# A change to a kernel

A Trainium2 kernel in Tile for eight cores. Each change is traced through the code before it is run; then its result is given, and at the end why.

## The inputs

From the reference program:

~~~python
D_MODEL = 1024
BATCH = 1
SEQ = 512
DEPTH = 1
CHUNK = 64
HEAD_DIM = 64
N_BRANCH = 4
BRANCH_WIDTH = D_MODEL // N_BRANCH
CONV_WIDTH = 3
SC_WIDTH = BRANCH_WIDTH
SB_HEADS = BRANCH_WIDTH // HEAD_DIM
SB_WIDTH = SB_HEADS * HEAD_DIM
SB_BLOCK = 128
RW_HEADS = BRANCH_WIDTH // HEAD_DIM
RW_WIDTH = RW_HEADS * HEAD_DIM
RW_DECAY_LORA = 64
RW_A_LORA = 64
RW_GATE_LORA = 128
RW_GN_EPS = 64e-5
RW_DECAY_SCALE = math.exp(-0.5)
SG_GROUPS = 4
SG_WIDTH = BRANCH_WIDTH
SG_GROUP_WIDTH = SG_WIDTH // SG_GROUPS
SG_CHUNK = 128
D_FF = ((8 * D_MODEL // 3 + 127) // 128) * 128
RMS_EPS = 1e-6
LN_EPS = 1e-5
SC_OFF = 0
SB_OFF = SC_OFF + 3 * SC_WIDTH
RW_OFF = SB_OFF + 3 * SB_WIDTH
RW_COLS = 3 * RW_WIDTH + RW_DECAY_LORA + RW_A_LORA + RW_GATE_LORA
SG_OFF = RW_OFF + RW_COLS
GATE_OFF = SG_OFF + 2 * SG_WIDTH
IN_COLS = GATE_OFF + N_BRANCH * D_MODEL
kernel_name = "hybrid_gated_parallel_streaming_encoder"
~~~

The reference program's inputs, by name, type and shape, before any split over the cores:

~~~text
x: bfloat16 [1, 512, 1024]
mix_norm_g: bfloat16 [1, 1024]
w_in: bfloat16 [1, 1024, 7168]
gate_b: bfloat16 [1, 4096]
sc_conv_w: bfloat16 [1, 3, 256]
sc_out: bfloat16 [1, 256, 1024]
sb_out: bfloat16 [1, 256, 1024]
rw_mu: bfloat16 [1, 1024]
rw_w0: bfloat16 [1, 256]
rw_w2: bfloat16 [1, 64, 256]
rw_a0: bfloat16 [1, 256]
rw_a2: bfloat16 [1, 64, 256]
rw_g2: bfloat16 [1, 128, 256]
rw_k_k: bfloat16 [1, 256]
rw_k_a: bfloat16 [1, 256]
rw_r_k: bfloat16 [1, 4, 64]
rw_gn_g: bfloat16 [1, 256]
rw_gn_b: bfloat16 [1, 256]
rw_out: bfloat16 [1, 256, 1024]
sg_ln_g: bfloat16 [1, 256]
sg_ln_b: bfloat16 [1, 256]
sg_w: bfloat16 [1, 4, 128, 128]
sg_b: bfloat16 [1, 4, 128]
sg_out: bfloat16 [1, 256, 1024]
w_o: bfloat16 [1, 1024, 1024]
ffn_norm_g: bfloat16 [1, 1024]
w_up: bfloat16 [1, 1024, 5632]
ffn_conv_w: bfloat16 [1, 3, 5632]
w_down: bfloat16 [1, 2816, 1024]
final_norm_g: bfloat16 [1024]
~~~

## The kernel

This version passes the check below. Parts that the changes do not touch are left out, as marked.

~~~python
from concourse import mybir
import concourse.bass as bass
import numpy as np
import ml_dtypes
AF = mybir.ActivationFunctionType
ALU = mybir.AluOpType
BF = mybir.dt.bfloat16
F32 = mybir.dt.float32
I32 = mybir.dt.int32
G8 = [list(range(8))]
def input_shard_spec():
    hd = ("core_a", "core_b")
    return {
        "rw_w0": (None, hd), "rw_a0": (None, hd), "rw_k_k": (None, hd), "rw_k_a": (None, hd),
        "rw_gn_g": (None, hd), "rw_gn_b": (None, hd), "rw_r_k": (None, hd, None),
        "sc_conv_w": (None, None, hd), "rw_w2": (None, None, hd), "rw_a2": (None, None, hd),
        "rw_g2": (None, None, hd), "sc_out": (None, None, hd), "sb_out": (None, None, hd),
        "rw_out": (None, None, hd), "sg_out": (None, None, hd),
    }
def _consts():
    p = np.arange(128)[:, None]
    a = p % 64
# ... lines 23 to 60 left out
def kernel(tc, ins, outs):
# ... lines 62 to 69 left out
    V, A, P, T, SP = nc.vector, nc.scalar, nc.gpsimd, nc.tensor, nc.sync
# ... lines 71 to 75 left out
    with tc.sbuf_pool(name="sb", bufs=1) as pool:
        MAIN = ("w_o", "w_u", "w_d", "evA", "evB", "evD", "evK", "evV", "evS", "evM", "mt", "gfn", "gfin", "xr",
                "pf", "wsc", "wsg", "wsb", "wrw", "hT", "cb", "cf", "cI", "nhalf", "dmy")
        XS = ("xt0", "xt1", "xh", "jk", "xn0", "xn1", "xnh")
        YS = ("aT", "ath", "akp", "acr", "aat", "gth", "mg0", "mg1", "mg2", "mg3", "mga1", "mga3")
# ... lines 81 to 86 left out
        def tl(shape, dt, name, tag=None, bufs=1):
            if not late[0] and any(name.startswith(m) for m in MAIN):
                p_ = pool
            elif name in XS:
                p_ = poolX
            elif name in YS:
                p_ = poolY[0]
            else:
                p_ = cur[0]
            if tag is None:
                return p_.tile(shape, dt, name=name)
            return p_.tile(shape, dt, name=name, tag=tag, bufs=bufs)
        xt = [tl([128, 1024], BF, f"xt{i}") for i in range(2)]
        xh = tl([2, 1024], BF, "xh")
        p128 = tl([10, 128], BF, "p128")
        p64 = tl([7, 64], BF, "p64")
        p64b = tl([6, 64], BF, "p64b")
        pgb = tl([4, 256], BF, "pgb")
        flg = tl([128, 1], F32, "flg")
        cI = tl([128, 128], BF, "cI")
        cb = tl([128, cb_np.shape[1] - 128], BF, "cb")
        cf = tl([128, 448], F32, "cf")
        nhalf = tl([128, 4], F32, "nhalf")
        V.memset(nhalf[:], -0.5)
        dmy0 = tl([128, 1], F32, "dmy0")
        A.activation(dmy0[:], nhalf[:, 0:1], AF.Tanh)
        A.dma_start(out=p128[2:10, :], in_=ins["mix_norm_g"][0].rearrange("(r c) -> r c", c=128))
        A.dma_start(out=cI[:], in_=cb_t[:, 0:128])
        A.dma_start(out=p128[0:2, :], in_=ins["rw_mu"][0, 768:1024].rearrange("(r c) -> r c", c=128))
        for n_, r_ in (("rw_w0", 3), ("rw_a0", 4), ("rw_k_k", 5), ("rw_k_a", 6)):
            P.dma_start(out=p64[r_:r_ + 1, :], in_=ins[n_][:, :])
        for i in range(2):
            SP.dma_start(out=xt[i][:], in_=ins["x"][0, bass.ds(s * 256 + i * 128, 128), :])
        SP.dma_start(out=xh[:], in_=ins["x"][0, bass.ds(s * 254, 2), :])
        SP.dma_start(out=p64[0:3, :], in_=ins["rw_mu"][0, 0:768].rearrange("(g c) -> g c", g=3)[:, bass.ds(h * 64, 64)])
        def C(k):
            o, n = off[k]
            return cI[:] if k == "ident" else cb[:, o - 128:o - 128 + n]
# ... lines 125 to 131 left out
        def ld64(dst, base, g):
            SP.dma_start(out=dst[:, :, g, :], in_=wv[:, :, bass.ds(base + g * 256 + h * 64, 64)])
# ... lines 134 to 155 left out
        w_g = tl([128, 8, 4, 256], BF, "w_g")
        def ld_g(b_):
            SP.dma_start(out=w_g[:, :, b_, :], in_=wv[:, :, bass.ds(3072 + b_ * 1024 + h * 256, 256)])
        ld_g(0)
        mneg = tl([128, 1024], BF, "mneg")
# ... lines 161 to 194 left out
        for hf in range(2):
# ... lines 196 to 198 left out
        def bulk_load(out_, in_):
            d = SP.dma_start(out=out_, in_=in_)
            if len(bulk) >= 3:
                tc.add_manual_dep(d.ins, bulk[-3].ins.name,
                                  mybir.DependencyInfo(mybir.DependencyClass.Sync, mybir.DependencyReason.DATA), reason="pace")
            bulk.append(d)
        w_o = tl([128, 8, 1024], BF, "w_o")
# ... lines 206 to 215 left out
        def load_wd(m_):
            w_ = 128 if m_ < 2 else 96
            t_ = tl([w_, 8, 1024], BF, f"w_d{m_}")
            for q_ in range(8):
                bulk_load(t_[:, q_, :], wdv[m_ * 128:m_ * 128 + w_, q_, :])
            w_d.append(t_)
# ... lines 222 to 230 left out
        evM = tl([128, 8, 128], BF, "evM")
        mt = tl([128, 8, 2, 64], BF, "mt")
        P.memset(mt[:], 0.0)
        psctx = tc.psum_pool(name="ps", bufs=1)
        pp = psctx.__enter__()
        def pst(shape, dt, tag, bufs):
            return pp.tile(shape, dt, tag=tag, bufs=bufs, name=tag)
        ET = mybir.EngineType
# ... lines 239 to 248 left out
        def small_params():
            V.tensor_scalar(out=om128[:], in0=q128[:, 0:2], scalar1=-1.0, scalar2=1.0, op0=ALU.mult, op1=ALU.add)
            V.tensor_scalar(out=om64[:], in0=q64[:, 0:3], scalar1=-1.0, scalar2=1.0, op0=ALU.mult, op1=ALU.add)
            V.tensor_scalar(out=hwa[:], in0=q64[:, 3:5], scalar1=0.5, scalar2=None, op0=ALU.mult)
            V.tensor_scalar(out=hka[:, 0:1], in0=q64[:, 6:7], scalar1=0.5, scalar2=None, op0=ALU.mult)
            V.tensor_scalar(out=hka[:, 1:2], in0=q64[:, 6:7], scalar1=-0.5, scalar2=1.0, op0=ALU.mult, op1=ALU.add)
        hgb = tl([128, 8], F32, "hgb")
        def late_params():
            prb = pst([128, 6], BF, "tp", 1)
            T.transpose(prb[0:64, :], p64b[:], ident[0:6, 0:6])
            T.transpose(prb[64:128, :], p64b[:], ident[0:6, 0:6])
            V.tensor_copy(q64[:, 7:13], prb[:])
            pgt = pst([128, 2, 4], BF, "tp", 1)
            for j_ in range(2):
                T.transpose(pgt[:, j_, :], pgb[:, j_ * 128:j_ * 128 + 128], ident[0:4, 0:4])
            V.tensor_scalar(out=hgb[:].rearrange("p (b j) -> p j b", j=2), in0=pgt[:], scalar1=0.5, scalar2=None, op0=ALU.mult)
        def rsq_pool(dst, src, add, n):
            np_ = src.shape[0]
            t_ = cur[0].tile([128, 4], F32, name="rt", tag="rt", bufs=2)
            P.tensor_scalar(out=t_[0:np_, 0:n], in0=src, scalar1=1.0, scalar2=float(add), op0=ALU.mult, op1=ALU.add)
            P.tensor_tensor(out=dst, in0=t_[0:np_, 0:n], in1=nhalf[0:np_, 0:n], op=ALU.pow)
# ... lines 270 to 273 left out
        def junk():
            return tl([128, 1024], BF, "jk", "jk", 2)
        V.scalar_tensor_tensor(out=junk()[:], in0=xt[0][:], scalar=1.0, in1=xt[0][:], op0=ALU.mult, op1=ALU.mult, accum_out=ss[0][:])
        A.activation(junk()[:], xt[1][:], AF.Square, accum_out=ss[1][:])
        A.activation(junk()[0:2, :], xh[:], AF.Square, accum_out=ss[2][0:2, :])
        pwm = pst([128, 512], F32, "pj", 2)
        def warm(n, w, src):
            for _ in range(n):
                T.matmul(pwm[:, 0:src.shape[-1]], lhsT=w, rhs=src, start=True, stop=True)
        warm(4, xt[0][:, 0:128], xt[0][:, 0:512])
        T.transpose(pr[:, 0:10], p128[:], ident[0:10, 0:10])
        T.transpose(pr[0:64, 10:17], p64[:], ident[0:7, 0:7])
        T.transpose(pr[64:128, 10:17], p64[:], ident[0:7, 0:7])
        warm(6, xt[1][:, 0:128], xt[1][:, 0:512])
        xn = [tl([128, 1024], BF, f"xn{i}") for i in range(2)]
        xnh = tl([2, 1024], BF, "xnh")
        for i in range(2):
            rsq_pool(rs[i][:], ss[i][:], EPS1, 1)
        rsq_pool(rs[2][0:2, :], ss[2][0:2, :], EPS1, 1)
        P.tensor_scalar(out=rs[2][0:2, :], in0=rs[2][0:2, :], scalar1=flg[0:2, :], scalar2=None, op0=ALU.mult)
        V.tensor_scalar(out=xn[0][:], in0=xt[0][:], scalar1=rs[0][:], scalar2=None, op0=ALU.mult)
        V.tensor_scalar(out=g32[:], in0=pr[:, 2:10], scalar1=32.0, scalar2=None, op0=ALU.mult)
        V.tensor_copy(q128[:, 0:2], pr[:, 0:2])
        V.tensor_copy(q64[:, 0:7], pr[:, 10:17])
        V.tensor_scalar(out=xn[1][:], in0=xt[1][:], scalar1=rs[1][:], scalar2=None, op0=ALU.mult)
        ph = pst([128, 8, 2], BF, "tp", 1)
        pts = []
        for i in range(2):
            pt = pst([128, 8, 128], BF, "rw", 2)
            for k in range(8):
                T.transpose(pt[:, k, :], xn[i][:, k * 128:k * 128 + 128], ident)
            pts.append(pt)
        for i in range(2):
            pt = pts[i]
            c0 = 2 + 128 * i
            for k in range(3):
                A.activation(hT[:, k, c0:c0 + 128], pt[:, k, :], AF.Copy, scale=g32[:, k:k + 1])
            V.tensor_tensor(out=hT[:, 3:8, c0:c0 + 128], in0=pt[:, 3:8, :],
                            in1=g32[:, 3:8].unsqueeze(2).to_broadcast([128, 5, 128]), op=ALU.mult)
# ... lines 313 to 316 left out
        V.tensor_tensor(out=hT[:, :, 0:2], in0=ph[:], in1=g32[:].unsqueeze(2).to_broadcast([128, 8, 2]), op=ALU.mult)
# ... lines 318 to 321 left out
        def proj128(w, col, c0, n, tag, bufs):
            ps = pst([128, n], F32, tag, bufs)
            for k in range(8):
                T.matmul(ps[:], lhsT=w[:, k, col:col + 128], rhs=hT[:, k, c0:c0 + n], start=(k == 0), stop=(k == 7))
            return ps
        def projPC(w, g, c0, n, tag, bufs):
            ps = pst([128, n], F32, tag, bufs)
            for k in range(8):
                for j in range(2):
                    T.matmul(ps[64 * j:64 * j + 64, :], lhsT=w[:, k, g, :], rhs=hT[:, k, c0 + 128 * j:c0 + 128 * j + n],
                             start=(k == 0), stop=(k == 7))
            return ps
# ... lines 334 to 336 left out
        def lerp_a(ps, n, om, name):
            t1 = tl([128, n], F32, name + "t", "lt%d" % n, 2)
            A.activation(t1[:], ps[:, 1:n + 1], AF.Copy, scale=om)
            return t1
        def lerp_b(ps, t1, n, mu, dt, name):
            z = tl([128, n], dt, name)
            V.scalar_tensor_tensor(out=z[:], in0=ps[:, 0:n], scalar=mu, in1=t1[:], op0=ALU.mult, op1=ALU.add)
            return z
        def v2(t):
            return t[:].rearrange("p (a b) -> p a b", a=2)
        def q4(fn):
            for i in range(2):
                for j in range(2):
                    fn(i, slice(64 * j, 64 * j + 64))
        def bc2(ap, n=64):
            return ap.unsqueeze(1).to_broadcast([128, 2, n])
        st_ = {}
        def proj_half(ps, w, g, c0, n, hf):
            for k in range(4 * hf, 4 * hf + 4):
                for j in range(2):
                    T.matmul(ps[64 * j:64 * j + 64, :], lhsT=w[:, k, g, :], rhs=hT[:, k, c0 + 128 * j:c0 + 128 * j + n],
                             start=(k == 0), stop=(k == 7))
        def mm8(ps, lf, rf, hf):
            for k in range(4 * hf, 4 * hf + 4):
                T.matmul(ps[:], lhsT=lf(k), rhs=rf(k), start=(k == 0), stop=(k == 7))
        def branch_a():
            ps_c = pst([128, 130], F32, "pj", 2)
            proj_half(ps_c, w_a, 1, 0, 130, 0)
            yield
            proj_half(ps_c, w_a, 1, 0, 130, 1)
            yield
            cs = tl([128, 130], F32, "cs")
            A.copy(cs[:], ps_c[:])
            ps_x = pst([128, 130], F32, "pj", 2)
            proj_half(ps_x, w_a, 2, 0, 130, 0)
            yield
            proj_half(ps_x, w_a, 2, 0, 130, 1)
            yield
            cx = tl([128, 130], F32, "cx")
            V.tensor_tensor(out=cx[:], in0=ps_x[:], in1=cs[:], op=ALU.mult)
            ps_b = pst([128, 130], F32, "tp", 1)
            proj_half(ps_b, w_a, 0, 0, 130, 0)
            yield
            proj_half(ps_b, w_a, 0, 0, 130, 1)
            ca = tl([128, 128], F32, "ca")
            P.tensor_scalar(out=ca[:], in0=cx[:, 2:130], scalar1=q64[:, 12:13], scalar2=None, op0=ALU.mult)
            yield
            cb2 = tl([128, 128], F32, "cb2")
            V.scalar_tensor_tensor(out=cb2[:], in0=cx[:, 1:129], scalar=q64[:, 11:12], in1=ca[:], op0=ALU.mult, op1=ALU.add)
            yield
            cc3 = tl([128, 128], F32, "cc3")
            V.scalar_tensor_tensor(out=cc3[:], in0=cx[:, 0:128], scalar=q64[:, 10:11], in1=cb2[:], op0=ALU.mult, op1=ALU.add)
            yield
            ya_ = tl([64, 256], BF, "ya_")
            for j in range(2):
                J = slice(64 * j, 64 * j + 64)
                V.tensor_tensor(out=ya_[:, 128 * j:128 * j + 128], in0=ps_b[J, 2:130], in1=cc3[J, :], op=ALU.mult)
            yield
            cc.remote_dma_broadcast_einops(evA[:], ya_[:], remote_sem=semA, repeat="R p f -> S p R f")
            cc.wait_inc(semA, 16, acquire=[evA[:]])
            yield
        def branch_d():
            GC = float(np.sqrt(2 / np.pi))
            hd = tl([128, 8, 128], BF, "hd")
            P.tensor_copy(hd[:], hT[:, :, bass.ds(2 + hh * 128, 128)])
            yield
            ps_sv = pst([128, 256], F32, "pj", 2)
            for hf in range(2):
                mm8(ps_sv, lambda k: hd[:, k, :], lambda k: w_sv[:, k, :], hf)
# ... lines 406 to 415 left out
            yield
            ps_su = pst([128, 128], F32, "pj", 2)
            for hf in range(2):
                mm8(ps_su, lambda k: w_su[:, k, :], lambda k: hd[:, k, :], hf)
# ... lines 420 to 427 left out
            tv = tl([128, 256], F32, "gvt")
            A.activation(tv[:], av[:], AF.Tanh, scale=GC)
            P.tensor_scalar(out=au[:], in0=au[:], scalar1=0.044715, scalar2=1.0, op0=ALU.mult, op1=ALU.add)
            P.tensor_tensor(out=au[:], in0=au[:], in1=zu[:], op=ALU.mult)
# ... lines 432 to 434 left out
            tu = tl([128, 128], F32, "gut")
            A.activation(tu[:], au[:], AF.Tanh, scale=GC)
            yield
            bs_ = tl([128, 6], F32, "bs_")
# ... lines 439 to 446 left out
            yield
            vn = tl([128, 128], F32, "vn")
            V.tensor_scalar(out=vn[:], in0=gv[:, bass.ds(gp * 128, 128)], scalar1=ba_[:, 0:1], scalar2=rv[:], op0=ALU.subtract, op1=ALU.mult)
            yield
            vn2 = tl([128, 128], F32, "vn2")
            P.tensor_tensor(out=vn2[:], in0=vn[:], in1=sgg[:], op=ALU.mult)
            vl = tl([128, 128], BF, "vl")
            P.tensor_tensor(out=vl[:], in0=vn2[:], in1=sgb[:], op=ALU.add)
            yield
            pmx = pst([128, 128], F32, "at", 1)
            for g_ in range(2):
                T.matmul(pmx[64 * g_:64 * g_ + 64, :], lhsT=vl[:, 64 * g_:64 * g_ + 64], rhs=wT[:, g_, :], start=True, stop=True)
            yield
            mx = tl([128, 128], F32, "mx")
            V.tensor_tensor(out=mx[:], in0=pmx[:], in1=sbs[:], op=ALU.add)
            yd = tl([128, 128], BF, "yd")
            V.scalar_tensor_tensor(out=yd[:], in0=mx[:], scalar=0.5, in1=gu[:], op0=ALU.mult, op1=ALU.mult)
            yield
            cc.remote_dma_broadcast_einops(evD[:], yd[:], remote_sem=semD, repeat="R p f -> S p R f")
            cc.wait_inc(semD, 16, acquire=[evD[:]])
            yield
        def branch_g():
            ps_g = pst([128, 257], F32, "pj", 2)
            for hf in range(2):
                mm8(ps_g, lambda k: w_wag[:, k, 128:256], lambda k: hT[:, k, 1:258], hf)
                yield
            zgt = lerp_a(ps_g, 256, om128[:, 1:2], "zg")
            yield
            zg = lerp_b(ps_g, zgt, 256, q128[:, 1:2], F32, "zg")
            rkr = tl([128, 128], BF, "rkr")
            V.scalar_tensor_tensor(out=rkr[:], in0=st_["zr"][:], scalar=q64[:, 7:8], in1=st_["km"][:], op0=ALU.mult, op1=ALU.mult)
            yield
            tg = tl([128, 256], F32, "tg")
            A.activation(tg[:], zg[:], AF.Tanh, scale=0.5)
            yield
            sg = tl([128, 256], BF, "sg")
            P.tensor_scalar(out=sg[:], in0=tg[:], scalar1=0.5, scalar2=0.5, op0=ALU.mult, op1=ALU.add)
            yield
            pgb = pst([128, 2, 128], F32, "pj", 2)
            for j in range(2):
                T.matmul(pgb[64 * j:64 * j + 64, 0, :], lhsT=wg2[:], rhs=sg[:, 128 * j:128 * j + 128], start=True, stop=True)
            T.matmul(pgb[:, 1, :], lhsT=C("bones"), rhs=rkr[:], start=True, stop=True)
            yield
            gs = tl([128, 128], F32, "gs")
            A.copy(gs[:], pgb[:, 0, :])
            bo = tl([128, 128], F32, "bo")
            V.tensor_tensor(out=bo[:], in0=pgb[:, 1, :], in1=st_["zv"][:], op=ALU.mult)
            bob = tl([128, 128], F32, "bob")
            P.tensor_scalar(out=bob[:], in0=bo[:], scalar1=q64[:, 9:10], scalar2=None, op0=ALU.add)
            st_["gs"], st_["bob"] = gs, bob
            yield
        def branch_t():
            vsel = tl([128, 4, 64], BF, "vsel")
            aT = tl([128, 4, 256], BF, "aT")
            th, cR, at = {}, {}, {}
            def scores(qb):
                psc = pst([128, 512], F32, "at", 1)
                T.matmul(psc[:], lhsT=ident, rhs=mneg[:, qb * 512:qb * 512 + 512], start=True, stop=False)
                T.matmul(psc[:], lhsT=st_["qT"][:, 128 * qb:128 * qb + 128], rhs=evK[:, bass.ds(2 * h, 2), :], start=False, stop=True)
                return psc
            def keep(qb, psc):
                th[qb] = tl([128, 512], F32, "ath", "ath", 2)
                A.activation(th[qb][:], psc[:], AF.Tanh, scale=0.5)
            def kp(qb):
                P.tensor_scalar(out=th[qb][:], in0=th[qb][:], scalar1=-0.5, scalar2=0.5, op0=ALU.mult, op1=ALU.add)
                cR[qb] = tl([128, 513], F32, "acr", "acr", 2)
                P.memset(cR[qb][:, 512:513], 1.0)
            def scan(qb, hf):
                o = 256 - 256 * hf
                V.tensor_tensor_scan(out=cR[qb][:, o:o + 256][:, ::-1], data0=th[qb][:, o:o + 256][:, ::-1], data1=th[qb][:, o:o + 256][:, ::-1],
                                     initial=(1.0 if hf == 0 else cR[qb][:, 256:257]), op0=ALU.mult, op1=ALU.bypass)
            def diff(qb):
                at[qb] = tl([128, 512], BF, "aat", "aat", 2)
                for hf in range(2):
                    P.tensor_tensor(out=at[qb][:, hf * 256:hf * 256 + 256], in0=cR[qb][:, 1 + hf * 256:257 + hf * 256], in1=cR[qb][:, hf * 256:hf * 256 + 256], op=ALU.subtract)
            def trn(qb):
                pat = pst([128, 4, 128], BF, "tp", 1)
                for kb in range(4):
                    T.transpose(pat[:, kb, :], at[qb][:, kb * 128:kb * 128 + 128], ident)
                return pat
            p0 = scores(0)
# ... lines 528 to 555 left out
            yield
            pyb = pst([64, 256], F32, "at", 1)
            for kb in range(4):
                T.matmul(pyb[:], lhsT=vsel[:, kb, :], rhs=aT[:, kb, :], start=(kb == 0), stop=(kb == 3))
            yield
            yb = tl([64, 256], BF, "yb")
            A.copy(yb[:], pyb[:])
            yield
            cc.remote_dma_broadcast_einops(evB[:], yb[:], remote_sem=semB, repeat="R p f -> S p R f")
            cc.wait_inc(semB, 16, acquire=[evB[:]])
            yield
        gth = tl([128, 4, 2, 256], BF, "gth")
        def branch_G():
            prev = None
            for b_ in (0, 3, 1, 2):
                for dt in range(2):
                    pg = pst([128, 256], F32, "pj", 2)
                    for hf in range(2):
                        mm8(pg, lambda k: w_g[:, k, b_, dt * 128:dt * 128 + 128], lambda k: hT[:, k, 2:258], hf)
                        if hf == 0 and prev is not None:
                            prev()
                        if hf == 0:
                            yield
                    def prev(pg=pg, b_=b_, dt=dt):
                        A.activation(gth[:, b_, dt, :], pg[:], AF.Tanh, scale=0.5, bias=hgb[:, 2 * b_ + dt:2 * b_ + dt + 1])
                    yield
            prev()
            yield
        def zmm(b_, nm, ev, tags):
            pz_ = []
            evr = ev[:].rearrange("p (h s) f -> p h s f", s=2)
            for dt in range(2):
                pzz = pst([128, 256], F32, *tags)
                if nm == "sg_out":
                    for c_ in range(2):
                        for g_ in range(2):
                            T.matmul(pzz[:, 128 * c_:128 * c_ + 128], lhsT=wo_[nm][:, g_, dt * 128:dt * 128 + 128],
                                     rhs=evr[:, 2 * g_ + c_, bass.ds(s, 1), :], start=(g_ == 0), stop=(g_ == 1))
                else:
                    for g_ in range(4):
                        T.matmul(pzz[:], lhsT=wo_[nm][:, g_, dt * 128:dt * 128 + 128],
                                 rhs=evr[:, g_, bass.ds(s, 1), :], start=(g_ == 0), stop=(g_ == 3))
                pz_.append(pzz)
            return pz_
        def zmul(b_, pz_):
            t_ = tl([128, 2, 256], F32, f"mg{b_}", "ath", 2)
            for dt in range(2):
                V.scalar_tensor_tensor(out=t_[:, dt, :], in0=gth[:, b_, dt, :], scalar=1.0, in1=pz_[dt][:], op0=ALU.add, op1=ALU.mult)
            return t_
        def zadd(b_, x_, y_):
            n_ = tl([128, 2, 256], F32, f"mga{b_}", "acr", 2)
            for dt in range(2):
                P.tensor_tensor(out=n_[:, dt, :], in0=x_[:, dt, :], in1=y_[:, dt, :], op=ALU.add)
            return n_
        gens = {"a": branch_a(), "d": branch_d(), "g": branch_g(), "t": branch_t(), "G": branch_G()}
        def fill(spec):
            for c_ in spec:
                if c_ != " ":
                    next(gens[c_])
        ps_wa = proj128(w_wag, 0, 1, 257, "pj", 2)
        t1wa = lerp_a(ps_wa, 256, om128[:, 0:1], "zwa")
        zwa = lerp_b(ps_wa, t1wa, 256, q128[:, 0:1], BF, "zwa")
        fill("d")
        ps_k = projPC(w_r, 1, 1, 129, "pj", 2)
        tw = tl([64, 256], BF, "tw")
        A.activation(tw[:], zwa[0:64, :], AF.Tanh)
        t1k = lerp_a(ps_k, 128, om64[:, 1:2], "zk")
        zk = lerp_b(ps_k, t1k, 128, q64[:, 1:2], F32, "zk")
        ps_r = projPC(w_r, 0, 1, 129, "pj", 2)
        ps_v = projPC(w_r, 2, 1, 129, "tp", 1)
        pslw = pst([128, 128], F32, "rw", 2)
# ... lines 627 to 631 left out
        kq = tl([128, 128], BF, "kq")
        A.activation(kq[:], zk[:], AF.Square, scale=q64[:, 5:6])
        kx = tl([128, 128], F32, "kx")
        V.tensor_scalar(out=kx[:], in0=zk[:], scalar1=q64[:, 5:6], scalar2=None, op0=ALU.mult)
        thw = tl([128, 128], F32, "thw")
        tha = tl([128, 128], F32, "tha")
        A.activation(thw[:], pslw[:], AF.Tanh, scale=0.5, bias=hwa[:, 0:1])
        pss = pst([128, 2], F32, "rw2", 1)
        T.matmul(pss[:], lhsT=kq[:], rhs=C("bones")[:, 0:65:64], start=True, stop=True)
        A.activation(tha[:], psla[:], AF.Tanh, scale=0.5, bias=hwa[:, 1:2])
        ps_qk = pst([128, 256], F32, "at", 1)
        for k in range(8):
            T.matmul(ps_qk[:], lhsT=w_q[:, k, 0:2, :], rhs=hT[:, k, 2:258], start=(k == 0), stop=(k == 7))
        CW = 0.5 * float(np.exp(-0.5))
        xs = tl([128, 2], F32, "xs")
        V.tensor_scalar(out=xs[:], in0=pss[:], scalar1=1e-24, scalar2=None, op0=ALU.max)
# ... lines 648 to 650 left out
        V.tensor_scalar(out=lw[:], in0=thw[:], scalar1=-CW, scalar2=-CW, op0=ALU.mult, op1=ALU.add)
        L = tl([128, 2, 64], F32, "L")
        V.tensor_tensor_scan(out=L[:].rearrange("p a b -> p (a b)"), data0=rst, data1=lw[:], initial=0.0, op0=ALU.mult, op1=ALU.add)
# ... lines 654 to 656 left out
        V.tensor_scalar(out=nag[:], in0=tha[:], scalar1=-0.5, scalar2=-0.5, op0=ALU.mult, op1=ALU.add)
        kms = tl([128, 128], F32, "kms")
        A.activation(kms[:], tha[:], AF.Identity, scale=hka[:, 0:1], bias=hka[:, 1:2])
        km = tl([128, 128], F32, "km")
        P.tensor_tensor(out=km[:], in0=zk[:], in1=kms[:], op=ALU.mult)
# ... lines 662 to 672 left out
        V.tensor_tensor(out=kn[:], in0=kx[:], in1=pkn[:], op=ALU.mult)
        ar = tl([128, 2, 2, 64], BF, "ar")
        V.tensor_tensor(out=ar[:, :, 0, :], in0=v2(kn), in1=E1[:, :, 0:64], op=ALU.mult)
        bn = tl([128, 128], F32, "bn")
        V.tensor_tensor(out=bn[:], in0=kn[:], in1=nag[:], op=ALU.mult)
        bt = tl([128, 2, 64], BF, "bt")
        V.tensor_tensor(out=bt[:], in0=v2(bn), in1=En[:], op=ALU.mult)
        V.tensor_tensor(out=ar[:, :, 1, :], in0=v2(zr), in1=E1[:, :, 1:65], op=ALU.mult)
# ... lines 681 to 689 left out
        for b_ in range(2):
# ... lines 691 to 694 left out
        q4(lambda i, J: T.matmul(pX[J, i, :], lhsT=ar[J, i, 0, :], rhs=bt[J, i, :], start=True, stop=True))
        pA = pst([128, 2, 4, 64], F32, "rwA", 1)
        q4(lambda i, J: T.matmul(pA[J, i, 0:2, :], lhsT=bt[J, i, :], rhs=ar[J, i, :, :], start=True, stop=True))
        q4(lambda i, J: T.matmul(pA[J, i, 2:4, :], lhsT=kt[J, i, :], rhs=ar[J, i, :, :], start=True, stop=True))
        PT = tl([128, 2, 2, 64], BF, "PT0")
# ... lines 700 to 710 left out
        RX = tl([128, 2, 3, 64], BF, "RX")
        fill("a a")
        AM = tl([128, 2, 3, 64], BF, "AM")
        V.tensor_tensor(out=PT[:, :, 0, :], in0=pA[:, :, 0, :], in1=bc2(C("xt16")), op=ALU.mult)
        V.tensor_tensor(out=Pn[:], in0=pX[:], in1=bc2(C("x16")), op=ALU.mult)
        zv = lerp_b(ps_v, t1v, 128, q64[:, 2:3], BF, "zv")
        st_["zv"] = zv
        V.tensor_tensor(out=RX[:, :, 2, :], in0=pX[:], in1=bc2(C("xof")), op=ALU.mult)
        V.tensor_tensor(out=AM[:, 0, :, :], in0=pA[:, 0, 1:4, :],
                        in1=C("m4")[:, 64:256].rearrange("p (a b) -> p a b", a=3), op=ALU.mult)
# ... lines 721 to 729 left out
        for st in range(4):
            last = st == 3
            pa = pst([128, 2, 2, 64], F32, "rw", 2)
            if not last:
                q4(lambda i, J: T.matmul(pa[J, i, :, :], lhsT=Pn[J, i, :], rhs=PT[J, i, :, :], start=True, stop=True))
                pb = pst([128, 2, 64], F32, "rw2", 1)
                q4(lambda i, J: T.matmul(pb[J, i, :], lhsT=PT[J, i, 0, :], rhs=Pn[J, i, :], start=True, stop=True))
            else:
                q4(lambda i, J: T.matmul(pa[J, i, 1, :], lhsT=Pn[J, i, :], rhs=PT[J, i, 1, :], start=True, stop=True))
            PT2 = tl([128, 2, 2, 64], BF, f"PT{st + 1}", "PTt_", 2)
            if not last:
                Pn2 = tl([128, 2, 64], BF, f"Pn{st + 1}", "Pnt_", 2)
                A.copy(Pn2[:], pb[:])
                V.tensor_copy(PT2[:, :, 0, :], pa[:, :, 0, :])
            V.tensor_tensor(out=PT2[:, :, 1, :], in0=pa[:, :, 1, :], in1=PT[:, :, 1, :], op=ALU.add)
            PT, Pn = PT2, Pn2
            if st == 0:
                V.tensor_tensor(out=AM[:, 1, :, :], in0=pA[:, 1, 1:4, :],
                                in1=C("m4")[:, 64:256].rearrange("p (a b) -> p a b", a=3), op=ALU.mult)
                late_params()
            elif st == 1:
                pT = pst([128, 2, 4, 64], F32, "rwA", 1)
                q4(lambda i, J: T.matmul(pT[J, i, 0, :], lhsT=ar[J, i, 0, :], rhs=i64[J, :], start=True, stop=True))
                q4(lambda i, J: T.matmul(pT[J, i, 1, :], lhsT=bh[J, i, :], rhs=i64[J, :], start=True, stop=True))
                q4(lambda i, J: T.matmul(pT[J, i, 2, :], lhsT=kh[J, i, :], rhs=i64[J, :], start=True, stop=True))
                q4(lambda i, J: T.matmul(pT[J, i, 3, :], lhsT=zv2[J, i, :], rhs=i64[J, :], start=True, stop=True))
                A.copy(tm[:, 0, :, :], pT[:, 0, 1:4, :])
                A.copy(tm[:, 1, :, :], pT[:, 1, 1:4, :])
                A.copy(RX[:, :, 0, :], pT[:, :, 0, :])
            elif st == 2:
                fill("a t")
            else:
                pAV = pst([128, 2, 64], F32, "rwA", 1)
                q4(lambda i, J: T.matmul(pAV[J, i, :], lhsT=AM[J, i, 1, :], rhs=tm[J, i, 2, :], start=True, stop=True))
                A.copy(RX[:, :, 1, :], pAV[:])
                fill("a t")
        pRN = [pst([128, 3, 64], F32, "rw", 2), pst([128, 3, 64], F32, "rw", 2)]
        pNT = pst([128, 2, 64], F32, "rw2", 1)
        q4(lambda i, J: T.matmul(pNT[J, i, :], lhsT=RX[J, i, 2, :], rhs=PT[J, i, 1, :], start=True, stop=True))
        q4(lambda i, J: T.matmul(pRN[i][J, :, :], lhsT=PT[J, i, 1, :], rhs=RX[J, i, :, :], start=True, stop=True))
        NT = tl([128, 2, 64], BF, "NT")
        V.tensor_copy(NT[:], pNT[:])
        RN = tl([128, 2, 3, 64], BF, "RN")
        A.copy(RN[:, 0, :, :], pRN[0][:])
        V.tensor_copy(RN[:, 1, :, :], pRN[1][:])
        fill("t a a t")
        pN2 = pst([128, 2, 64], F32, "rw2", 1)
        q4(lambda i, J: T.matmul(pN2[J, i, :], lhsT=RN[J, i, 2, :], rhs=NT[J, i, :], start=True, stop=True))
        pR1 = pst([128, 2, 2, 64], F32, "rw", 2)
        q4(lambda i, J: T.matmul(pR1[J, i, :, :], lhsT=NT[J, i, :], rhs=RN[J, i, 0:2, :], start=True, stop=True))
        N2 = tl([128, 2, 64], BF, "N2")
        A.copy(N2[:], pN2[:])
        R1 = tl([128, 2, 2, 64], BF, "R1")
        V.tensor_tensor(out=R1[:], in0=pR1[:], in1=RN[:, :, 0:2, :], op=ALU.add)
        fill("a G G t")
        pWU = pst([128, 2, 2, 64], F32, "rw", 2)
        q4(lambda i, J: T.matmul(pWU[J, i, :, :], lhsT=N2[J, i, :], rhs=R1[J, i, :, :], start=True, stop=True))
        WU = tl([128, 2, 2, 64], BF, "WU")
        V.tensor_tensor(out=WU[:], in0=pWU[:], in1=R1[:], op=ALU.add)
        fill("t a d d")
        pPF = pst([128, 2, 2, 64], F32, "rw", 2)
        q4(lambda i, J: T.matmul(pPF[J, i, 0, :], lhsT=WU[J, i, 0, :], rhs=tm[J, i, 0, :], start=True, stop=True))
        q4(lambda i, J: T.matmul(pPF[J, i, 1, :], lhsT=WU[J, i, 0, :], rhs=AM[J, i, 0, :], start=True, stop=True))
        PTt = tl([128, 2, 64], BF, "PTt")
        V.tensor_tensor(out=PTt[:], in0=pPF[:, :, 0, :], in1=dg[:], op=ALU.add)
        FT = tl([128, 2, 64], BF, "FT")
        V.tensor_tensor(out=FT[:], in0=pPF[:, :, 1, :], in1=ar[:, :, 1, :], op=ALU.add)
        fill("d d t")
        J0, J1 = slice(0, 64), slice(64, 128)
        Jc = (J0, J0, J1, J1)
        cji = ((0, 0), (0, 1), (1, 0), (1, 1))
        pQ = [pst([128, 128], F32, tg_, nb_) for tg_, nb_ in (("rw", 2), ("rw", 2), ("rw2", 1), ("rwA", 1))]
        SP_ = tl([128, 4, 128], BF, "SP_")
        def chainQ(c):
            j, i = cji[c]
            for Jo in ((Jc[c + 1],) if c < 3 else (J0, J1)):
                o = pQ[c][Jo, 0:64]
                T.matmul(o, lhsT=tm[Jc[c], i, 0, :], rhs=WU[Jc[c], i, 1, :], start=True, stop=False)
                T.matmul(o, lhsT=tm[Jc[c], i, 1, :], rhs=tm[Jc[c], i, 2, :], start=False, stop=(c == 0))
        def chainP(c):
            j, i = cji[c]
            for Jo in ((Jc[c + 1],) if c < 3 else (J0, J1)):
                if c > 0:
                    T.matmul(pQ[c][Jo, 0:64], lhsT=PTt[Jc[c], i, :], rhs=SP_[Jc[c], c, 0:64], start=False, stop=True)
                if c < 3:
                    T.matmul(pQ[c][Jo, 64:128], lhsT=PTt[Jc[c], i, :],
                             rhs=(i64[J0, :] if c == 0 else SP_[Jc[c], c, 64:128]), start=True, stop=True)
            if c < 3:
                V.tensor_copy(SP_[Jc[c + 1], c + 1, :], pQ[c][Jc[c + 1], :])
        for c in range(4):
            chainQ(c)
        chainP(0)
        fill("g t d")
        chainP(1)
        fill("g d")
        chainP(2)
        fill("G t d g")
        chainP(3)
        sE = tl([128, 64], BF, "sE")
        V.tensor_copy(sE[:], pQ[3][:, 0:64])
        cc.remote_dma_broadcast_einops(evS[:], sE[:], remote_sem=semS, repeat="R p f -> S p R f")
        cc.wait_inc(semS, 16, acquire=[evS[:]])
        pH = pst([128, 2, 64], F32, "rw", 2)
        HT = tl([128, 4, 64], BF, "HT")
# ... lines 834 to 837 left out
        V.tensor_copy(HT[J1, 2:4, :], pH[J1, :, :])
        pY = [pst([128, 64], F32, "rwA", 1), pst([128, 64], F32, "rw2", 1)]
        for c in range(4):
            j, i = cji[c]
            J = Jc[c]
            T.matmul(pY[i][J, :], lhsT=AM[J, i, 0, :], rhs=WU[J, i, 1, :], start=True, stop=False)
            T.matmul(pY[i][J, :], lhsT=AM[J, i, 2, :], rhs=tm[J, i, 2, :], start=False, stop=False)
            if c > 0:
                T.matmul(pY[i][J, :], lhsT=FT[J, i, :], rhs=SP_[J, c, 0:64], start=False, stop=False)
        fill("g G t d")
        fill("G g G d")
        fill("G t g t d")
        Sin = tl([128, 64], BF, "Sin")
        V.tensor_scalar(out=Sin[:], in0=evS[:, bass.ds(2 * h, 1), :].rearrange("p a b -> p (a b)"), scalar1=flg[:], scalar2=None, op0=ALU.mult)
        for c in range(4):
            j, i = cji[c]
            T.matmul(pY[i][Jc[c], :], lhsT=(FT[Jc[c], i, :] if c == 0 else HT[Jc[c], c, :]), rhs=Sin[Jc[c], :], start=False, stop=True)
        bs2 = tl([128, 2, 6], F32, "bs2")
        ba2 = tl([128, 2, 2], F32, "ba2")
        for i in range(2):
            V.bn_stats(out=bs2[:, i, :], in_=pY[i][:])
        for i in range(2):
            V.bn_aggr(out=ba2[:, i, :], in_=bs2[:, i, :])
        rg = tl([128, 2], F32, "rg")
        rsq_pool(rg[:], ba2[:, :, 1], 64e-5, 2)
        fill("G d t G d g")
        yn = tl([128, 2, 64], BF, "yn")
        for i in range(2):
            V.tensor_scalar(out=yn[:, i, :], in0=pY[i][:], scalar1=ba2[:, i, 0:1], scalar2=rg[:, i:i + 1], op0=ALU.subtract, op1=ALU.mult)
        fill("G d t t G g")
        pyt = pst([128, 2, 64], F32, "rw2", 1)
        q4(lambda i, J: T.matmul(pyt[J, i, :], lhsT=yn[J, i, :], rhs=i64[J, :], start=True, stop=True))
        y1 = tl([128, 128], F32, "y1")
        V.scalar_tensor_tensor(out=y1[:], in0=pyt[:].rearrange("p a b -> p (a b)"), scalar=q64[:, 8:9], in1=st_["bob"][:], op0=ALU.mult, op1=ALU.add)
        yc = tl([64, 256], BF, "yc")
        for j in range(2):
            J = slice(64 * j, 64 * j + 64)
            V.tensor_tensor(out=yc[:, 128 * j:128 * j + 128], in0=y1[J, :], in1=st_["gs"][J, :], op=ALU.mult)
        cc.remote_dma_broadcast_einops(evC[:], yc[:], remote_sem=semC, repeat="R p f -> S p R f")
        cc.wait_inc(semC, 16, acquire=[evC[:]])
        fill("G t d")
        pz0 = zmm(0, "sc_out", evA, ("rw", 2))
        z0 = zmul(0, pz0)
        pz3 = zmm(3, "sg_out", evD, ("rw", 2))
        z3 = zmul(3, pz3)
        acc = zadd(3, z0, z3)
        fill("G G G")
        pz1 = zmm(1, "sb_out", evB, ("rw", 2))
        z1 = zmul(1, pz1)
        acc = zadd(1, acc, z1)
        fill("G G")
        pz_ = zmm(2, "rw_out", evC, ("rw", 2))
        t_ = tl([128, 2, 256], F32, "mg2", "ath", 2)
        for dt in range(2):
            V.scalar_tensor_tensor(out=t_[:, dt, :], in0=gth[:, 2, dt, :], scalar=1.0, in1=pz_[dt][:], op0=ALU.add, op1=ALU.mult)
            V.tensor_tensor(out=mt[:, bass.ds(4 * s, 4), dt, :], in0=acc[:, dt, :].rearrange("p (q t) -> p q t", q=4),
                            in1=t_[:, dt, :].rearrange("p (q t) -> p q t", q=4), op=ALU.add)
        msctx.__exit__(None, None, None)
        cctx.__exit__(None, None, None)
        with tc.collective(replica_groups=G8, shared_outs=[evM[:]], sems=1) as c2:
            (sm,) = c2.sems
            c2.remote_dma_broadcast_einops(evM[:], mt[:].rearrange("p a b c -> p a (b c)"), remote_sem=sm, rearrange="R p S f -> S p R f")
            c2.wait_inc(sm, 16, acquire=[evM[:]])
        ms = tl([128, 4, 128], BF, "ms")
        V.tensor_copy(ms[:], evM[:].rearrange("p (h s) f -> p h s f", s=2)[:, :, bass.ds(sq, 1), :].rearrange("p h o f -> p h (o f)"))
        psctx.__exit__(None, None, None)
        psctx = tc.psum_pool(name="ps2", bufs=1)
        pp2 = psctx.__enter__()
        pu = [pp2.tile([128 if m % 3 < 2 else 96, 512], F32, name=f"pu{m}") for m in range(6)]
        pX1 = pp2.tile([128, 512], F32, name="pX1")
        for kc in range(8):
            for hf in range(2):
                T.matmul(pX1[64 * hf:64 * hf + 64, :], lhsT=ms[:, kc // 2, (kc % 2) * 64:(kc % 2) * 64 + 64],
                         rhs=w_o[:, kc, hf * 512:hf * 512 + 512], start=(kc == 0), stop=(kc == 7))
        yctx.__exit__(None, None, None)
        p1ctx.__exit__(None, None, None)
# ... lines 914 to 920 left out
        pfp = pp2.tile([128, 36], BF, name="pfp", tag="pmisc")
# ... lines 922 to 930 left out
        V.tensor_scalar(out=gf[:], in0=pfp[:, 24:32], scalar1=32.0, scalar2=None, op0=ALU.mult)
        gl = tl([128, 512], F32, "gl")
        P.tensor_scalar(out=gl[:], in0=gfin[:], scalar1=32.0, scalar2=None, op0=ALU.mult)
        def rowscale(ssq, nm):
            pm = pp2.tile([128, 1], F32, name="pm", tag="pmisc")
            T.matmul(pm[:], lhsT=pairm, rhs=ssq[:], start=True, stop=True)
            r0 = tl([128, 1], F32, nm + "r0")
            V.tensor_copy(r0[:], pm[:])
            r_ = tl([128, 1], F32, nm + "r")
            rsq_pool(r_[:], r0[:], EPS1, 1)
            return r_
        def warm2(n, w, src):
            pw2 = pp2.tile([128, 512], F32, name="pw2", tag="pmisc")
            for _ in range(n):
                T.matmul(pw2[:, 0:src.shape[-1]], lhsT=w, rhs=src, start=True, stop=True)
        x1 = tl([128, 512], F32, "x1")
        x1b = tl([128, 512], BF, "x1b")
        jn = tl([128, 512], F32, "jn")
        sn = tl([128, 1], F32, "sn")
        V.scalar_tensor_tensor(out=x1[:], in0=pX1[:], scalar=0.5, in1=xr[:], op0=ALU.mult, op1=ALU.add)
        V.scalar_tensor_tensor(out=jn[:], in0=x1[:], scalar=1.0, in1=x1[:], op0=ALU.mult, op1=ALU.mult, accum_out=sn[:])
        A.copy(x1b[:], x1[:])
        dmy = tl([128, 1], F32, "dmy_")
        A.activation(dmy[:], x1b[:, 0:1], AF.Silu)
        rn = rowscale(sn, "n2")
        h2 = tl([128, 512], BF, "h2")
        V.tensor_scalar(out=h2[:], in0=x1b[:], scalar1=rn[:], scalar2=None, op0=ALU.mult)
        ph2 = pp2.tile([128, 4, 128], BF, name="ph2", tag="pmisc")
        for j in range(4):
            T.transpose(ph2[:, j, :], h2[:, j * 128:j * 128 + 128], ident)
        h2m = [tl([128, 128], BF, f"h2m{j}") for j in range(4)]
        gfv = gf[:].rearrange("p (f j) -> p j f", f=2)
        for j in range(4):
            if j % 2 == 0:
                V.tensor_tensor(out=h2m[j][:].rearrange("p (f t) -> p f t", f=2), in0=ph2[:, j, :].rearrange("p (f t) -> p f t", f=2),
                                in1=gfv[:, j, :].unsqueeze(2).to_broadcast([128, 2, 64]), op=ALU.mult)
            else:
                for hf in range(2):
                    A.activation(h2m[j][:, hf * 64:hf * 64 + 64], ph2[:, j, hf * 64:hf * 64 + 64], AF.Copy, scale=gf[:, hf * 4 + j:hf * 4 + j + 1])
        with tc.collective(replica_groups=G8, shared_outs=[e[:] for e in evH], sems=4) as c3:
            for j in range(4):
                c3.remote_dma_broadcast_einops(evH[j][:], h2m[j][:], remote_sem=c3.sems[j], repeat="R p f -> S p R f")
            for j in range(4):
                c3.wait_inc(c3.sems[j], 16, acquire=[evH[j][:]])
        def upmm(m, k_):
            j, hf = k_ // 2, k_ % 2
            w_ = 128 if m % 3 < 2 else 96
            c0 = (m % 3) * 128
            T.matmul(pu[m][:], lhsT=w_u[:, hf * 4 + j, m // 3, c0:c0 + w_],
                     rhs=evH[j][:, :, hf * 64:hf * 64 + 64], start=(k_ == 0), stop=(k_ == 7))
        acts = []
        for q in range(3):
            w_ = 128 if q < 2 else 96
            for k_ in range(8):
# ... lines 985 to 987 left out
            for m in (q, q + 3):
                u_ = tl([w_, 512], F32, f"up{m}")
                A.activation(u_[:], pu[m][:], AF.Copy, scale=fc[0:w_, 4 * m + 2:4 * m + 3])
                V.scalar_tensor_tensor(out=u_[:, 1:512], in0=pu[m][:, 0:511], scalar=fc[0:w_, 4 * m + 1:4 * m + 2], in1=u_[:, 1:512], op0=ALU.mult, op1=ALU.add)
                V.scalar_tensor_tensor(out=u_[:, 2:512], in0=pu[m][:, 0:510], scalar=fc[0:w_, 4 * m:4 * m + 1], in1=u_[:, 2:512], op0=ALU.mult, op1=ALU.add)
                us.append(u_)
            sl = tl([w_, 512], F32, f"sl{q}")
            A.activation(sl[:], us[0][:], AF.Silu)
            a_ = tl([w_, 512], BF, f"act{q}")
            (P if q < 2 else V).tensor_tensor(out=a_[:], in0=sl[:], in1=us[1][:], op=ALU.mult)
            acts.append(a_)
        with tc.collective(replica_groups=G8, shared_outs=[e[:] for e in evF], sems=3) as c4:
            for m in range(3):
# ... lines 1001 to 1003 left out
        pD = pp2.tile([128, 512], F32, name="pD", tag="pX1")
# ... lines 1005 to 1011 left out
        V.tensor_tensor(out=x2[:], in0=pD[:], in1=x1[:], op=ALU.add)
# ... lines 1013 to 1015 left out
        V.tensor_tensor(out=xg[:], in0=x2[:], in1=gl[:], op=ALU.mult)
        rf = rowscale(sf, "n3")
        ob = tl([128, 512], BF, "ob")
        V.tensor_scalar(out=ob[:, 0:320], in0=xg[:, 0:320], scalar1=rf[:], scalar2=None, op0=ALU.mult)
        A.activation(ob[:, 320:512], xg[:, 320:512], AF.Copy, scale=rf[:])
        with tc.collective(replica_groups=G8, shared_outs=[evO[:]], sems=1) as c5:
            (sm,) = c5.sems
# ... lines 1023 to 1025 left out
        for hf in range(2):
# ... lines 1027 to 1030 left out
~~~

## The check

Each version is built for the chip and then run in the instruction-level simulator with its race detector on. The run must end, and the outputs must be finite and agree with the reference within bounds. A version can fail by a data race, a semaphore race, a deadlock, NaN or inf, wrong values, a read of memory that it has not written, or a refusal by the build. The simulator fills memory that was never written with NaN and refuses most reads of bytes that still belong to an earlier tile. Tile gives a tile its slot at its first write; tiles of one tag take their slots in the order in which the code first writes them, while other ready work may be reordered; a deadlock over slots is found when the kernel is built.

## Change 1, to the kernel above

~~~diff
--- before.py
+++ after.py
@@ -108,6 +108,8 @@
         cf = tl([128, 448], F32, "cf")
         nhalf = tl([128, 4], F32, "nhalf")
         V.memset(nhalf[:], -0.5)
+        zz = tl([128, 512], BF, "dmyz")
+        V.memset(zz[:], 0.0)
         dmy0 = tl([128, 1], F32, "dmy0")
         A.activation(dmy0[:], nhalf[:, 0:1], AF.Tanh)
         A.dma_start(out=p128[2:10, :], in_=ins["mix_norm_g"][0].rearrange("(r c) -> r c", c=128))
@@ -280,11 +282,11 @@
         def warm(n, w, src):
             for _ in range(n):
                 T.matmul(pwm[:, 0:src.shape[-1]], lhsT=w, rhs=src, start=True, stop=True)
-        warm(4, xt[0][:, 0:128], xt[0][:, 0:512])
+        warm(13, zz[:, 0:128], zz[:])
         T.transpose(pr[:, 0:10], p128[:], ident[0:10, 0:10])
         T.transpose(pr[0:64, 10:17], p64[:], ident[0:7, 0:7])
         T.transpose(pr[64:128, 10:17], p64[:], ident[0:7, 0:7])
-        warm(6, xt[1][:, 0:128], xt[1][:, 0:512])
+        warm(5, xt[1][:, 0:128], xt[1][:, 0:512])
         xn = [tl([128, 1024], BF, f"xn{i}") for i in range(2)]
         xnh = tl([2, 1024], BF, "xnh")
         for i in range(2):
@@ -453,7 +455,7 @@
             vl = tl([128, 128], BF, "vl")
             P.tensor_tensor(out=vl[:], in0=vn2[:], in1=sgb[:], op=ALU.add)
             yield
-            pmx = pst([128, 128], F32, "at", 1)
+            pmx = pst([128, 128], F32, "rw2", 1)
             for g_ in range(2):
                 T.matmul(pmx[64 * g_:64 * g_ + 64, :], lhsT=vl[:, 64 * g_:64 * g_ + 64], rhs=wT[:, g_, :], start=True, stop=True)
             yield
@@ -565,22 +567,21 @@
             cc.wait_inc(semB, 16, acquire=[evB[:]])
             yield
         gth = tl([128, 4, 2, 256], BF, "gth")
+        done_G = []
         def branch_G():
-            prev = None
             for b_ in (0, 3, 1, 2):
                 for dt in range(2):
                     pg = pst([128, 256], F32, "pj", 2)
                     for hf in range(2):
                         mm8(pg, lambda k: w_g[:, k, b_, dt * 128:dt * 128 + 128], lambda k: hT[:, k, 2:258], hf)
-                        if hf == 0 and prev is not None:
-                            prev()
-                        if hf == 0:
-                            yield
-                    def prev(pg=pg, b_=b_, dt=dt):
-                        A.activation(gth[:, b_, dt, :], pg[:], AF.Tanh, scale=0.5, bias=hgb[:, 2 * b_ + dt:2 * b_ + dt + 1])
-                    yield
-            prev()
-            yield
+                        if hf == 1:
+                            done_G.append((pg, b_, dt))
+                        yield
+        def branch_E():
+            while True:
+                pg, b_, dt = done_G.pop(0)
+                A.activation(gth[:, b_, dt, :], pg[:], AF.Tanh, scale=0.5, bias=hgb[:, 2 * b_ + dt:2 * b_ + dt + 1])
+                yield
         def zmm(b_, nm, ev, tags):
             pz_ = []
             evr = ev[:].rearrange("p (h s) f -> p h s f", s=2)
@@ -607,7 +608,7 @@
             for dt in range(2):
                 P.tensor_tensor(out=n_[:, dt, :], in0=x_[:, dt, :], in1=y_[:, dt, :], op=ALU.add)
             return n_
-        gens = {"a": branch_a(), "d": branch_d(), "g": branch_g(), "t": branch_t(), "G": branch_G()}
+        gens = {"a": branch_a(), "d": branch_d(), "g": branch_g(), "t": branch_t(), "G": branch_G(), "E": branch_E()}
         def fill(spec):
             for c_ in spec:
                 if c_ != " ":
@@ -747,6 +748,7 @@
                 V.tensor_tensor(out=AM[:, 1, :, :], in0=pA[:, 1, 1:4, :],
                                 in1=C("m4")[:, 64:256].rearrange("p (a b) -> p a b", a=3), op=ALU.mult)
                 late_params()
+                fill("a a")
             elif st == 1:
                 pT = pst([128, 2, 4, 64], F32, "rwA", 1)
                 q4(lambda i, J: T.matmul(pT[J, i, 0, :], lhsT=ar[J, i, 0, :], rhs=i64[J, :], start=True, stop=True))
@@ -756,13 +758,14 @@
                 A.copy(tm[:, 0, :, :], pT[:, 0, 1:4, :])
                 A.copy(tm[:, 1, :, :], pT[:, 1, 1:4, :])
                 A.copy(RX[:, :, 0, :], pT[:, :, 0, :])
+                fill("G")
             elif st == 2:
-                fill("a t")
+                fill("t G")
             else:
                 pAV = pst([128, 2, 64], F32, "rwA", 1)
                 q4(lambda i, J: T.matmul(pAV[J, i, :], lhsT=AM[J, i, 1, :], rhs=tm[J, i, 2, :], start=True, stop=True))
                 A.copy(RX[:, :, 1, :], pAV[:])
-                fill("a t")
+                fill("t E G a")
         pRN = [pst([128, 3, 64], F32, "rw", 2), pst([128, 3, 64], F32, "rw", 2)]
         pNT = pst([128, 2, 64], F32, "rw2", 1)
         q4(lambda i, J: T.matmul(pNT[J, i, :], lhsT=RX[J, i, 2, :], rhs=PT[J, i, 1, :], start=True, stop=True))
@@ -772,7 +775,7 @@
         RN = tl([128, 2, 3, 64], BF, "RN")
         A.copy(RN[:, 0, :, :], pRN[0][:])
         V.tensor_copy(RN[:, 1, :, :], pRN[1][:])
-        fill("t a a t")
+        fill("a G t t")
         pN2 = pst([128, 2, 64], F32, "rw2", 1)
         q4(lambda i, J: T.matmul(pN2[J, i, :], lhsT=RN[J, i, 2, :], rhs=NT[J, i, :], start=True, stop=True))
         pR1 = pst([128, 2, 2, 64], F32, "rw", 2)
@@ -781,12 +784,12 @@
         A.copy(N2[:], pN2[:])
         R1 = tl([128, 2, 2, 64], BF, "R1")
         V.tensor_tensor(out=R1[:], in0=pR1[:], in1=RN[:, :, 0:2, :], op=ALU.add)
-        fill("a G G t")
+        fill("a E G G t")
         pWU = pst([128, 2, 2, 64], F32, "rw", 2)
         q4(lambda i, J: T.matmul(pWU[J, i, :, :], lhsT=N2[J, i, :], rhs=R1[J, i, :, :], start=True, stop=True))
         WU = tl([128, 2, 2, 64], BF, "WU")
         V.tensor_tensor(out=WU[:], in0=pWU[:], in1=R1[:], op=ALU.add)
-        fill("t a d d")
+        fill("E t a d d")
         pPF = pst([128, 2, 2, 64], F32, "rw", 2)
         q4(lambda i, J: T.matmul(pPF[J, i, 0, :], lhsT=WU[J, i, 0, :], rhs=tm[J, i, 0, :], start=True, stop=True))
         q4(lambda i, J: T.matmul(pPF[J, i, 1, :], lhsT=WU[J, i, 0, :], rhs=AM[J, i, 0, :], start=True, stop=True))
@@ -819,9 +822,9 @@
         for c in range(4):
             chainQ(c)
         chainP(0)
-        fill("g t d")
+        fill("d g g t")
         chainP(1)
-        fill("g d")
+        fill("G d")
         chainP(2)
         fill("G t d g")
         chainP(3)
@@ -844,9 +847,7 @@
             T.matmul(pY[i][J, :], lhsT=AM[J, i, 2, :], rhs=tm[J, i, 2, :], start=False, stop=False)
             if c > 0:
                 T.matmul(pY[i][J, :], lhsT=FT[J, i, :], rhs=SP_[J, c, 0:64], start=False, stop=False)
-        fill("g G t d")
-        fill("G g G d")
-        fill("G t g t d")
+        fill("g E G d g G d t t d g")
         Sin = tl([128, 64], BF, "Sin")
         V.tensor_scalar(out=Sin[:], in0=evS[:, bass.ds(2 * h, 1), :].rearrange("p a b -> p (a b)"), scalar1=flg[:], scalar2=None, op0=ALU.mult)
         for c in range(4):
@@ -860,13 +861,14 @@
             V.bn_aggr(out=ba2[:, i, :], in_=bs2[:, i, :])
         rg = tl([128, 2], F32, "rg")
         rsq_pool(rg[:], ba2[:, :, 1], 64e-5, 2)
-        fill("G d t G d g")
+        fill("t g E G")
         yn = tl([128, 2, 64], BF, "yn")
         for i in range(2):
             V.tensor_scalar(out=yn[:, i, :], in0=pY[i][:], scalar1=ba2[:, i, 0:1], scalar2=rg[:, i:i + 1], op0=ALU.subtract, op1=ALU.mult)
-        fill("G d t t G g")
-        pyt = pst([128, 2, 64], F32, "rw2", 1)
+        fill("t G g d")
+        pyt = pst([128, 2, 64], F32, "rwA", 1)
         q4(lambda i, J: T.matmul(pyt[J, i, :], lhsT=yn[J, i, :], rhs=i64[J, :], start=True, stop=True))
+        fill("t E")
         y1 = tl([128, 128], F32, "y1")
         V.scalar_tensor_tensor(out=y1[:], in0=pyt[:].rearrange("p a b -> p (a b)"), scalar=q64[:, 8:9], in1=st_["bob"][:], op0=ALU.mult, op1=ALU.add)
         yc = tl([64, 256], BF, "yc")
@@ -875,17 +877,16 @@
             V.tensor_tensor(out=yc[:, 128 * j:128 * j + 128], in0=y1[J, :], in1=st_["gs"][J, :], op=ALU.mult)
         cc.remote_dma_broadcast_einops(evC[:], yc[:], remote_sem=semC, repeat="R p f -> S p R f")
         cc.wait_inc(semC, 16, acquire=[evC[:]])
-        fill("G t d")
+        fill("t t d G d d G")
         pz0 = zmm(0, "sc_out", evA, ("rw", 2))
         z0 = zmul(0, pz0)
         pz3 = zmm(3, "sg_out", evD, ("rw", 2))
         z3 = zmul(3, pz3)
         acc = zadd(3, z0, z3)
-        fill("G G G")
+        fill("E G G E")
         pz1 = zmm(1, "sb_out", evB, ("rw", 2))
         z1 = zmul(1, pz1)
         acc = zadd(1, acc, z1)
-        fill("G G")
         pz_ = zmm(2, "rw_out", evC, ("rw", 2))
         t_ = tl([128, 2, 256], F32, "mg2", "ath", 2)
         for dt in range(2):
@@ -898,6 +899,9 @@
             (sm,) = c2.sems
             c2.remote_dma_broadcast_einops(evM[:], mt[:].rearrange("p a b c -> p a (b c)"), remote_sem=sm, rearrange="R p S f -> S p R f")
             c2.wait_inc(sm, 16, acquire=[evM[:]])
+        wmp = pst([128, 512], F32, "pj", 2)
+        for _ in range(7):
+            T.matmul(wmp[:], lhsT=mt[:, 0, :, :].rearrange("p b c -> p (b c)"), rhs=w_o[:, 0, 0:512], start=True, stop=True)
         ms = tl([128, 4, 128], BF, "ms")
         V.tensor_copy(ms[:], evM[:].rearrange("p (h s) f -> p h s f", s=2)[:, :, bass.ds(sq, 1), :].rearrange("p h o f -> p h (o f)"))
         psctx.__exit__(None, None, None)
@@ -943,6 +947,8 @@
             pw2 = pp2.tile([128, 512], F32, name="pw2", tag="pmisc")
             for _ in range(n):
                 T.matmul(pw2[:, 0:src.shape[-1]], lhsT=w, rhs=src, start=True, stop=True)
+        for _ in range(11):
+            T.matmul(pu[4][:], lhsT=ms[:, 0, :], rhs=w_o[:, 0, 0:512], start=True, stop=True)
         x1 = tl([128, 512], F32, "x1")
         x1b = tl([128, 512], BF, "x1b")
         jn = tl([128, 512], F32, "jn")
@@ -972,6 +978,8 @@
                 c3.remote_dma_broadcast_einops(evH[j][:], h2m[j][:], remote_sem=c3.sems[j], repeat="R p f -> S p R f")
             for j in range(4):
                 c3.wait_inc(c3.sems[j], 16, acquire=[evH[j][:]])
+        for _ in range(6):
+            T.matmul(pu[4][:], lhsT=h2m[0][:], rhs=w_o[:, 0, 0:512], start=True, stop=True)
         def upmm(m, k_):
             j, hf = k_ // 2, k_ % 2
             w_ = 128 if m % 3 < 2 else 96
~~~

### Trace

1. Hunks in order.
 - New tile `zz` "dmyz" [128,512] BF, memset by V.
 - Warm-up: 13 matmuls on `zz`, then 5 on `xt[1]`, all into `pwm` (tag pj).
 - `pmx`: tag at -> rw2.
 - branch_G is split. `done_G` carries `(pg, b_, dt)` to the new branch_E, which does the Tanh into `gth`.
 - `fill` strings are rewritten from st 0 to the end.
 - `pyt`: tag rw2 -> rwA.
 - `wmp` (pj): 7 matmuls reading `mt` and `w_o` after the c2 collective.
 - 11 matmuls into `pu[4]` reading `ms` and `w_o`.
 - 6 matmuls into `pu[4]` reading `h2m[0]` and `w_o`.

2. `zz`. The name "dmyz" starts with "dmy", which is in MAIN, so it lands in the lasting pool and costs 1 KiB per partition. `V.memset(zz[:], 0.0)` writes all 512 columns before `warm(13, zz[:, 0:128], zz[:])`. The stationary operand is 128 columns, the moving one 512, and the output is 2 KiB, one bank. Every matmul has start and stop set, so nothing accumulates. No reader of `pwm` is printed.

3. Do the G and E generators run dry or out of step? G has 4 x 2 x 2 = 16 yields. Running G count: st1 1, st2 2, st3 3, "a G t t" 4, "a E G G t" 6, "G d" 7, "G t d g" 8, the long string 10, "t g E G" 11, "t G g d" 12, "t t d G d d G" 14, "E G G E" 16. An item is appended on each even count.
 - E 1 in st3 is met at G=2, one item present.
 - E 2 at G=4, two appended. E 3 at G=6. E 4 at G=8. E 5 at G=10. E 6 at G=12.
 - E 7 at G=14, E 8 at G=16.
 `pop(0)` therefore always finds an item, and `next` never meets the end of G.

4. Is each `gth` slice written before its reader? The order is b = 0,3,1,2. `zmul(0)` and `zmul(3)` need items 1 to 4, all emitted by the long string. `zmul(1)` needs 5 and 6, emitted by "t g E G" and "t E". The mg2 loop needs 7 and 8, emitted by "E G G E". The bias `hgb` comes from `late_params()` in st 0, and the first E is in st 3. That holds.

5. The other branches.
 - g: "d g g t" 2, "G t d g" 3, the long string 6, "t g E G" 7, "t G g d" 8. branch_g has eight yields, and `st_["gs"], st_["bob"]` are set in the eighth segment, before `y1`.
 - a: the visible total is 8 before and after. The `ca` segment reads `q64[:, 12:13]`, which `late_params()` writes. The new "a a" comes after that call, and "a a" before the loop is unchanged. Some fills may sit in omitted lines.
 - t: 16 visible before and 16 after. The last two come before `zmm(1, ...)` reads `evB`.
 - d: 1, 3, 5, 6, 7, 8, 11, 12, 15, against 15 before. branch_d is partly omitted, but its total is unchanged and all of it precedes `zmm(3, ...)`.

6. Can delayed evacuation wedge pj, which has two slots? The order around it is pg1, pg2, pg3, then the branch_d tiles, `ps_g`, pg4. pg1 is freed by E 1, a Tanh that depends on `pg` and `hgb` only. E 2 and E 3 are alike. `ps_g` is freed by `lerp_b`, which needs no later pj tile, and `pgb` by `gs` and `bo`. No release needs a later tile of the tag, so there is no cycle in the printed lines.

7. `pmx` in rw2 and `pyt` in rwA, one slot each. `pY` holds rwA and rw2 until the two `yn` instructions read it. `pyt` reads `yn`, so its first write follows that release. If the printed yields are counted back from the fifteenth, `pmx` falls in segment 13, the first d of "t t d G d d G", after `pyt`. A `pmx` emitted anywhere after the two `yn` instructions would only wait, because completing `pY` does not depend on `pmx` there. Both fit in a bank. This closes on the `yn` reads.

8. `wmp`. It is taken before `psctx.__exit__`, so its pool is open. `mt[:, 0, :, :]` is [128,2,64], 128 stationary columns. `P.memset(mt[:], 0.0)` and the mg2 loop wrote it. The broadcast only reads `mt`, and "mt" and "w_o" are in MAIN. The pj slots come free after E 8. The lines that load `w_o` are partly omitted.

9. `pu[4]`: 4 % 3 = 1, so it has 128 rows and a 512-column output, one bank. Later `upmm` restarts it with `start=(k_ == 0)` on the same engine. The Trainium skill states that matmuls start and complete in program order, and that `first_mm` clears the bits and overwrites, so the junk cannot survive. `h2m[0]` is a phase-two tile written just before.

10. Where does `ms` live when the 11 matmuls read it? `ms = tl([128, 4, 128], BF, "ms")`: "ms" begins with no MAIN prefix ("mt" is not a match) and is in neither XS nor YS. It therefore falls to `p_ = cur[0]`. No line between there and the pX1 loop changes `cur[0]`. The pX1 loop was its last reader. Then come `yctx.__exit__(None, None, None)` and `p1ctx.__exit__(None, None, None)`, and only later `T.matmul(pu[4][:], lhsT=ms[:, 0, :], ...)`. The assignment of `cur[0]` is in omitted lines. The printed fallback and the exit of `p1ctx` point to the phase-one pool.

11. Does a line keep those bytes? Tiles meant to outlive phase one are named in MAIN: `evM`, `w_o`, `xr`, `cI`, `nhalf`. `ms` is not. After the exit, `gl`, `x1`, `x1b`, `jn` and others are made by `tl` and may take the bytes given up. `ms` holds 1 KiB per partition. No printed line re-creates it or delays the exit. If the releases gathered every accessor however late, the new tiles would wait and the read would be sound. No printed line shows that.

12. Weighing. The generator counts, tags, banks and operand shapes close. The one open place is the read of `ms` after `p1ctx.__exit__`, a read through a tile whose pool has been given back to later tiles. The likeliest forecast is a refused read of bytes that no longer belong to `ms`. A build refusal or a race on the same bytes is the next possibility, and a pass remains if the late reader is counted in the release.

Verdict before the run: it reads memory that it has not written, or goes out of bounds (chance of passing: 40 in 100).

### Result

The version passed the check.

## Why change 1 passed

A near version deadlocked:

~~~text
concourse.bass_interp.DeadlockException: Deadlock detected!
Tile tp_640 (needed by I-641, InstMatmult from kernel.py::260) is waiting for a slot of tag 'tp' (without tag= or offset=, a tile's tag is its name) of pool 'ps' (bufs=1); all of that tag's slots are held by tp_621.
If the tiles on a line above must be live at the same time, raise bufs= for their tag or give some of them another tag.
Core 0, ins I-642, InstMatmult from kernel.py::261 deadlocked waiting for instruction I-641, InstMatmult from kernel.py::260 to start in instruction I-642
[cut]
~~~

From that version to this one:

~~~diff
--- before.py
+++ after.py
@@ -748,6 +748,6 @@
                 V.tensor_tensor(out=AM[:, 1, :, :], in0=pA[:, 1, 1:4, :],
                                 in1=C("m4")[:, 64:256].rearrange("p (a b) -> p a b", a=3), op=ALU.mult)
+                late_params()
                 fill("a a")
-                late_params()
             elif st == 1:
                 pT = pst([128, 2, 4, 64], F32, "rwA", 1)
~~~

The tightest place is the single `tp` slot. `prb` and `pgt` in `late_params()` use it, and so does `ps_b` in `branch_a`. `ps_b` is freed only by the `ya_` products, which need `cc3`, then `cb2`, and `cb2` reads `q64[:, 11:12]`, written by `V.tensor_copy(q64[:, 7:13], prb[:])`.

The passing order is `late_params()` and then `fill("a a")`. `prb` and `pgt` are freed by a copy and a scaling that need nothing from `ps_b`, so `ps_b` gets the slot afterwards.

The near version swaps these two lines. `ps_b` takes the slot first, while `cb2`, emitted later, waits for the `q64` copy. That copy waits for `prb`, and `prb` waits for `ps_b`.

In the message `tp_640` is needed by I-641 and `tp_621` holds the slot. Sixteen matmuls, the tile `ca` and its instruction fill the ids between them exactly. With the two lines that the change adds above them, lines 260 and 261 of the message are the two transposes into `prb`. `ps_b` is the only `tp` tile that `branch_a`, and so the moved `fill("a a")`, can write. So the two tiles are `prb` and `ps_b`.

The bufs=1 limit comes from the code and the message; the cycle follows from the code. The swap would also let `ca` read `q64[:, 12:13]` before its write (not run).

On a chip. No chip run of this version is shown, and a pass in the simulator leaves that open.

The trace in hindsight. Steps 11 and 12 went wrong. They took step 10's "The printed fallback and the exit of `p1ctx`" as giving the bytes of `ms` away, although the new matmul is itself an accessor. A Tile release depends on all accessors of a tile, so later tiles wait for that read wherever `ms` lies. Step 11 named this rule and then required a printed line for it. The run refused no read.

No step visited tag `tp`, although step 12 says that the tags close. Step 5 noted that `ca` follows `late_params()`, but only for the data, not for the slot that `ps_b` and `prb` share. It also left "the visible total is 8" unresolved: `branch_a` has ten yields, and its broadcast is the tenth. Two calls must therefore be unprinted, and if they come before the loop the new `fill("a a")` is the very pair that writes `ps_b`. The printed yields and tags showed that risk.

To carry over. When interleaved generator work is moved past a helper that shares a one-slot tag, check whether freeing the held tile needs a value that the helper computes through that same tag.
